# A change to a kernel

A Trainium2 kernel in raw Bass. Each change is traced through the code before it is run; then its result is given, and at the end why.

## The inputs

From the reference program:

~~~python
D_MODEL = 1024
BATCH = 1
SEQ = 512
DEPTH = 1
DEC_BATCH = 1
DEC_SEQ = 32
PAST_LEN = 512
CHUNK = 64
GDN_HEADS = 8
GDN_DK = 128
GDN_DV = 128
GDN_DIM = GDN_HEADS * GDN_DK
GDN_VDIM = GDN_HEADS * GDN_DV
QKV_DIM = 2 * GDN_DIM + GDN_VDIM
CONV_W = 4
LRU_WIDTH = D_MODEL
LRU_BLOCKS = 8
LRU_BW = LRU_WIDTH // LRU_BLOCKS
LRU_C = 8.0
V_END = QKV_DIM
Z_END = V_END + GDN_VDIM
B_END = Z_END + GDN_HEADS
A_END = B_END + GDN_HEADS
LX_END = A_END + LRU_WIDTH
IN_DIM = LX_END + LRU_WIDTH
MIX_DIM = GDN_VDIM + LRU_WIDTH
N_EXPERTS = 64
TOP_K = 8
N_GROUPS = 8
TOPK_GROUPS = 4
EXPERT_FF = 256
SHARED_FF = 256
ROUTED_SCALE = 2.5
MOE_BLOCK = 128
DN_ALPHA = (2.0 * DEPTH) ** 0.25
DN_BETA = (8.0 * DEPTH) ** -0.25
LN_EPS = 1e-5
RMS_EPS = 1e-6
kernel_name = 'hybrid_gdn_rglru_moe_stream_step'
~~~

The reference program's inputs, by name, type and shape:

~~~text
x_prompt: float32 [1, 512, 1024]
x_sample: float32 [1, 32, 1024]
state_gdn_conv: float32 [1, 1, 3, 3072]
state_gdn: float32 [1, 1, 8, 128, 128]
state_lru_conv: float32 [1, 1, 3, 1024]
state_lru: float32 [1, 1, 1024]
w_in: float32 [1, 1024, 6160]
gdn_conv_w: float32 [1, 4, 3072]
gdn_a_log: float32 [1, 8]
gdn_dt_bias: float32 [1, 8]
gdn_norm_w: float32 [1, 128]
lru_conv_w: float32 [1, 4, 1024]
lru_conv_b: float32 [1, 1024]
lru_wa: float32 [1, 8, 128, 128]
lru_ba: float32 [1, 1024]
lru_wx: float32 [1, 8, 128, 128]
lru_bx: float32 [1, 1024]
lru_lambda: float32 [1, 1024]
w_out: float32 [1, 2048, 1024]
ln1_g: float32 [1, 1024]
ln1_b: float32 [1, 1024]
router_w: float32 [1, 1024, 64]
router_bias: float32 [1, 64]
exp_w_gate: float32 [1, 64, 1024, 256]
exp_w_up: float32 [1, 64, 1024, 256]
exp_w_down: float32 [1, 64, 256, 1024]
sh_w_gate: float32 [1, 1024, 256]
sh_w_up: float32 [1, 1024, 256]
sh_w_down: float32 [1, 256, 1024]
ln2_g: float32 [1, 1024]
ln2_b: float32 [1, 1024]
~~~

## The kernel

This version passes the check below. Parts that the changes do not touch are left out, as marked.

~~~python
import functools
from contextlib import ExitStack
import numpy as np
import concourse.bass as bass
from concourse import mybir
F32 = mybir.dt.float32
BF16 = mybir.dt.bfloat16
I32 = mybir.dt.int32
U32 = mybir.dt.uint32
F32R = mybir.dt.float32r
ALU = mybir.AluOpType
ACT = mybir.ActivationFunctionType
AX = mybir.AxisListType
P = 128
D = 1024
# ... lines 16 to 18 left out
DC = D // P
TILES = SEQ // P
# ... lines 21 to 27 left out
TW = S0 + DEC + 1
HALF = TW // 2
RW = TW + GAP
NE = 64
TOPK = 8
NG = 8
TOPG = 4
GE = NE // NG
FF = 256
# ... lines 37 to 42 stand in the diff
ALPHA = 2.0 ** 0.25
LN_EPS = 1e-5
RMS_EPS = 1e-6
# ... lines 46 to 50 left out
for _name, _n in (("ident", P), ("tri", P), ("before", P), ("ones", P), ("experts", NE), ("valid", TILES + 1), ("row", 1), ("ln_eps", 1), ("over", TILES + 1),
# ... lines 52 to 65 left out
    def __init__(self, engine, sem, base=0):
        self.engine, self.sem, self.n, self.base = engine, sem, 0, base
# ... lines 68 to 73 left out
    def link(self, instruction):
        self.done(instruction).wait()
# ... lines 76 to 79 left out
        at, n = self.table[name]
# ... lines 81 to 99 left out
class Memory:
    def __init__(self, nc, ctx):
# ... lines 102 to 107 left out
        self.ids = self.sbuf(ctx, "slot_ids", NE * 4, U32)
# ... lines 109 to 111 left out
        self.sums = [*(self.carve(self.kept_wide, D * i, D) for i in range(TILES)), self.carve(self.kept_rows, 0, D)]
        self.sums_begun = [ctx.enter_context(nc.semaphore(f"residual_{n}_loaded")) for n in range(TILES + 1)]
        self.norm_loaded = ctx.enter_context(nc.semaphore("last_norm_loaded"))
        self.w_out_begun = ctx.enter_context(nc.semaphore("w_out_first_loaded"))
        self.cleared = ctx.enter_context(nc.semaphore("table_cleared"))
        self.bank = [ctx.enter_context(nc.psum_tensor(f"bank{i}", [P, 512], F32)) for i in range(8)]
    def sbuf(self, ctx, name, words, dt=F32):
        return ctx.enter_context(self.nc.sbuf_tensor(name, [P, words], dt))
# ... lines 120 to 128 left out
    def shared_weights(self, ctx):
# ... lines 130 to 134 left out
        self.rows = [self.carve(self.zt, D * i, D) for i in range(ROWS)]
        self.rows_gathered = [ctx.enter_context(self.nc.semaphore(f"rows_gathered_{i}")) for i in range(ROWS)]
        self.gu_loaded, self.dn_loaded = ([ctx.enter_context(self.nc.semaphore(f"expert_{n}_loaded_{i}"))
                                           for i in range(RAW)] for n in ("gate_up", "down"))
# ... lines 139 to 145 left out
def projection_stage(nc, mem, dram):
    with ExitStack() as ctx:
        def sem(name):
            return ctx.enter_context(nc.semaphore(name))
        C, PR = mem.consts, mem.params
        carve = mem.carve
        def take(name, *dims, dt=F32):
            return carve(mem.sbuf(ctx, name, int(np.prod(dims)), dt), 0, *dims)
        w_raw = [carve(mem.w_out_first, DC * P * i, DC, P) for i in range(2)]
        w_hi = [take(f"w_hi{i}", DC, P, dt=F32R) for i in range(2)]
        w_lo = [take(f"w_lo{i}", DC, P, dt=F32R) for i in range(2)]
        x_hi, x_lo = take("x_hi", DC, TW, dt=F32R), take("x_lo", DC, TW, dt=F32R)
        t_r = carve(mem.kept_wide, 0, DC, TW)
        raw = [carve(mem.kept_rows, RW * i, RW) for i in range(4)]
        conv = [take(f"conv{i}", TW) for i in range(2)]
# ... lines 161 to 163 left out
        x_t, mult = zt, zt
# ... lines 165 to 182 left out
        s_xhi, s_xlo = sem("x_hi_ready"), sem("x_lo_ready")
# ... lines 184 to 200 left out
        empty = mem.ids[:, :].bitcast(F32).rearrange("p (e c) -> p e c", c=4)
        block = ctx.enter_context(nc.Block())
        @block.sync
        def _(sp):
# ... lines 205 to 212 left out
            for half in range(2):
                ks = slice(4 * half, 4 * half + 4)
# ... lines 215 to 224 left out
            for chunk in range(TILES + 1):
                sp.dma_start(table[chunk], mem.ids[:, :]).then_inc(mem.cleared, 16)
# ... lines 227 to 239 left out
        def project(pe, n, j, first=False):
# ... lines 241 to 244 left out
            for half in range(2):
                out = mem.bank[2 * (j % 2) + half][:, 0:HALF]
                at = slice(half * HALF, (half + 1) * HALF)
                for k in range(DC):
                    if isinstance(n, int) and n == 0 and half == 0:
                        pe.wait_ge(s_xlo, k + 1)
                    nc.tensor.matmul(out, wh[:, k, :], x_hi[:, k, at], start=(k == 0), stop=False)
# ... lines 252 to 308 left out
        def _(act):
# ... lines 310 to 345 left out
            for k in range(DC):
                act.wait_ge(s_x[k // 4], 16)
                nc.scalar.activation(x_hi[:, k, :], x_t[:, k, :], ACT.Copy).then_inc(s_xhi, 1)
# ... lines 349 to 398 left out
        def _(dve):
            steps = Steps(dve, s_v)
            def split(m):
                if m < NCH:
                    dve.wait_ge(s_whi, m + 1)
                    nc.vector.tensor_tensor(w_lo[m % 2], w_raw[m % 2], w_hi[m % 2], ALU.subtract).then_inc(s_wlo, 1)
# ... lines 405 to 449 left out
            for k in range(DC):
                dve.wait_ge(s_xhi, k + 1)
                nc.vector.tensor_tensor(x_lo[:, k, :], x_t[:, k, :], x_hi[:, k, :], ALU.subtract).then_inc(s_xlo, 1)
# ... lines 453 to 513 left out
def delta_rule_stage(nc, mem, dram, spent):
    with ExitStack() as ctx:
        def sem(name):
            return ctx.enter_context(nc.semaphore(name))
        C, PR = mem.consts, mem.params
# ... lines 519 to 553 left out
        s_xt, s_xc = sem("inverse_turned"), sem("inverse_ready")
# ... lines 555 to 606 left out
        def _(pe):
            def sums(t):
# ... lines 609 to 645 left out
            def with_k(t, which, first_bank, read, done):
                w = tiles[t][2]
                k, other = columns(t)[1], columns(t)[which]
# ... lines 649 to 669 left out
                            last = nc.tensor.transpose(out, left, C("ident")[0:w, 0:w])
# ... lines 671 to 681 left out
                            last = nc.tensor.transpose(out, left, C("ident")[0:w, 0:w])
                    last.then_inc(s_px, 1)
            def turn_inverse(t, level):
                w = tiles[t][2]
                xt = x_inv_t[t % 2]
                for q, _ in pairs:
# ... lines 688 to 691 left out
                    last.then_inc(s_xt, 1)
# ... lines 693 to 850 left out
        def _(act):
# ... lines 852 to 875 left out
            def decays(t):
                w = tiles[t][2]
                for g, hs in groups:
# ... lines 879 to 881 left out
                    for h in range(4):
                        rows = in_bank(row_banks(t) + g, w, w)[:, h, :] if t < TILES else few(6, 0)[:, 4 * g + h, :]
# ... lines 884 to 913 left out
            def copy_inverse(t, level):
                w = tiles[t][2]
                for q, hs in pairs:
                    act.wait_ge(s_xt, turned_steps(t, level, q))
# ... lines 918 to 945 left out
        def _(pool):
# ... lines 947 to 969 left out
            def log_decays(t):
# ... lines 971 to 973 left out
                pool.tensor_tensor(rg[0:w, :, 0:w], C("tri")[0:w, 0:w].unsqueeze(1).to_broadcast([w, H, w]),
                                   g_[0:w, t, :].unsqueeze(2).to_broadcast([w, H, w]), ALU.mult).then_inc(s_rg, 1)
# ... lines 976 to 1003 left out
        def _(dve):
# ... lines 1005 to 1045 left out
            def decayed_few(part, out, ready, done):
# ... lines 1047 to 1049 left out
                factor = norm[factor_set(TILES)][0:DEC, H:2 * H].unsqueeze(2).to_broadcast([DEC, H, DEC])
                nc.vector.tensor_tensor(out[0:DEC], out[0:DEC], factor, ALU.mult).then_inc(done, 2)
            def few_step(n):
# ... lines 1053 to 1058 left out
                if n % 2 == 0:
# ... lines 1060 to 1063 left out
                    if not level:
                        dve.wait_ge(s_p_few, 1)
                        nc.vector.tensor_tensor(x_inv_few[0:DEC], eye_few, joined_few[0:DEC], ALU.subtract)
                else:
                    dve.wait_ge(s_px_few, level + 1)
                    if 0 < level < levels_few - 1:
                        nc.vector.tensor_tensor(x_inv_few[0:DEC], x_inv_few[0:DEC], few(7, 0), ALU.subtract)
                    nc.vector.tensor_tensor(x_inv_t_few[0:DEC], x_inv_t_few[0:DEC] if level else eye_few, few(7, 1),
                                            ALU.subtract).then_inc(s_x_few, 1)
# ... lines 1073 to 1088 left out
            def join(t, level):
                w = tiles[t][2]
                xt = x_inv_t[t % 2]
                eye = C("ident")[0:w, 0:w].unsqueeze(1).to_broadcast([w, 2, w])
# ... lines 1093 to 1098 left out
                for q, hs in pairs:
                    if not level:
                        dve.wait_ge(s_p, inverse_steps(t, level, q))
                        nc.vector.tensor_tensor(x_inv[0:w, hs, 0:w], eye, joined[0:w, hs, 0:w], ALU.subtract)
                    dve.wait_ge(s_px, inverse_steps(t, level, q))
                    nc.vector.tensor_tensor(xt[0:w, hs, 0:w], xt[0:w, hs, 0:w] if level else eye,
                                            inverse_bank(t, q, w), ALU.subtract).then_inc(s_x, 1)
# ... lines 1106 to 1139 left out
            def scale_o(t):
                w, out = tiles[t][2], of_state(t)[3]
                nc.vector.tensor_tensor(out[0:w], out[0:w], o_rs[t // TILES][0:w].unsqueeze(2).to_broadcast([w, H, P]),
# ... lines 1143 to 1149 left out
            nc.vector.tensor_tensor(egd, gtot, gsum, ALU.subtract).then_inc(s_left, 1)
            nc.vector.tensor_copy(ident_b[:, :], C("ident"))
            nc.vector.tensor_copy(future_b[:, :].rearrange("p (h i) -> p h i", h=4),
                                  mem.delta_consts("future").unsqueeze(1).to_broadcast([P, 4, P])).then_inc(s_setup, 1)
# ... lines 1154 to 1187 left out
ROWS = 3
# ... lines 1189 to 1197 left out
def read_tokens(pool, dram, into, index):
    return pool.indirect_dma_start(out=into, out_offset=None, in_=dram["h1"],
                                   in_offset=bass.IndirectOffsetOnAxis(ap=index, axis=0),
                                   bounds_check=T - 1, oob_is_err=False)
class Routing:
    def __init__(self, mem):
        at = 0
        def take(*dims):
            nonlocal at
            view = mem.carve(mem.routing, at, *dims)
            at += int(np.prod(dims))
            return view
        self.chosen = mem.carve(mem.chosen, 0, TILES + 1, NE)
        self.ids = mem.carve(mem.ids, 0, NE, 4)
        self.extra_expert, self.extra_chunk = (take(P).bitcast(I32) for _ in range(2))
        self.n_extra = take(2).bitcast(I32)
        self.count, self.n, self.upto, self.first, self.begun = (take(NE) for _ in range(5))
        self.over = take(NE, TILES)
        self.extra_col = take(2)
def layer_norm(nc, steps, x, stats, gain, bias):
    for i in range(2):
        last = nc.vector.bn_stats(stats[:, 6 * i:6 * i + 6], x[:, 512 * i:512 * i + 512])
    steps.link(last)
    steps.link(nc.vector.bn_aggr(stats[:, 12:14], stats[:, 0:12]))
    steps.done(nc.vector.scalar_tensor_tensor(x, x, stats[:, 12:13], gain, ALU.subtract, ALU.mult))
# ... lines 1223 to 1228 left out
def mixing_stage(nc, mem, dram, route, spent, ctx, work):
    def sem(name):
        return ctx.enter_context(nc.semaphore(name))
    C, PR = mem.consts, mem.params
# ... lines 1233 to 1239 left out
    at = 0
    def take(*dims):
        nonlocal at
        view = carve(work, at, *dims)
        at += int(np.prod(dims))
        return view
    w_gu, h1_t, ln = take(DC, 2 * FF), take(DC, TW), take(2, D)
    w_dn, w_router = carve(mem.states, 0, FC, D), take(DC, NE)
    state = [carve(mem.states, H * P * i, H, P) for i in range(2)]
    mixed = h1_t
    act_g, hidden_t = [take(TW - 2 * P) for _ in range(2)], take(FC, TW)
    stats, biased, masked = take(32), take(NE), take(NE)
    scores = [take(NE) for _ in range(2)]
    best, group, group_best, group_f = take(NG, 8), take(NG), take(NG), take(NG)
    group_i, top_i = take(8).bitcast(U32), take(8).bitcast(U32)
    group_eq, group_on, penalty, top_v, total = take(NG, TOPG), take(NG), take(NG), take(8), take(2)
    expert, weight, rank = take(TOPK), take(TOPK), take(TOPK)
    hot, hot_s = take(TOPK, NE), take(TOPK, NE)
    entry_f = take(TILES + 1, TOPK, 4)
# ... lines 1259 to 1264 stand in the diff
    s_sh, s_ln, s_dnw = sem("shared_loaded"), sem("norm_loaded"), sem("shared_down_loaded")
    s_state, s_stored = sem("last_states_ready"), sem("states_stored")
    s_x = [sem(f"x_loaded_{t}") for t in range(TILES + 1)]
    s_copied, s_turned = sem("mix_copied"), sem("mix_turned")
    s_mix, s_x1, s_h1, s_ht, s_htr = sem("mixed"), sem("mix_read"), sem("h1_ready"), sem("h1_transposed"), sem("h1_t_ready")
    s_scored, s_sc, s_gu, s_g, s_hid = (sem("scores_ready"), sem("scores_read"), sem("shared_up"),
                                        sem("shared_gate_ready"), sem("shared_hidden"))
    s_dn, s_acc = sem("shared_down"), sem("residual_ready")
    s_h1out = [sem(f"h1_stored_{t}") for t in range(TILES + 1)]
# ... lines 1274 to 1279 stand in the diff
        return slice(tiles[t][1], tiles[t][1] + tiles[t][2])
    def group_columns(g):
        return slice(2 * P, TW - 1) if g == 0 else slice(0, 2 * P)
    def down_pair(i):
        return (4, 0, 4, 2, 4)[i]
    def sync(sp):
# ... lines 1286 to 1304 left out
        def store_h1(i):
            t, w = ORDER[i], tiles[ORDER[i]][2]
            sp.wait_ge(s_h1, i + 1)
            sp.dma_start(dram["h1"][P * t:P * t + w, :], h1[t][0:w]).then_inc(s_h1out[t], 16)
        for i in range(len(GROUPS[0])):
            store_h1(i)
        sp.wait_ge(s_mix, 2 * DC)
# ... lines 1312 to 1314 left out
            store_h1(i)
        for i, t in enumerate(ORDER):
# ... lines 1317 to 1323 stand in the diff
                if n >= 2:
                    pe.wait_ge(s_copied, n - 1)
# ... lines 1326 to 1332 left out
            if fs[-1] == 2 * DC - 1:
                last.then_inc(s_mix, 1)
        def turn_mixed(i):
# ... lines 1336 to 1339 left out
            for d in range(DC):
                last = nc.tensor.transpose(mem.bank[2 + d // 4][0:w, P * (d % 4):P * (d % 4) + P],
                                           mixed[:, d, columns(t)], C("ident"))
            last.then_inc(s_turned, 1)
        def turn_h1(i):
# ... lines 1345 to 1350 left out
            for k in range(DC):
                last = nc.tensor.transpose(mem.bank[4 + k // 4][:, P * (k % 4):P * (k % 4) + w],
                                           h1[t][0:w, P * k:P * k + P], C("ident")[0:w, 0:w])
# ... lines 1354 to 1365 left out
        def ranks(i):
# ... lines 1367 to 1369 left out
            for other in range(i + 1):
                last = nc.tensor.matmul(mem.bank[7][:, 0:NE], before_b[:, :] if other == i else ones_b[:, :],
                                        route.chosen[:, ORDER[other], :], start=(other == 0), stop=(other == i))
# ... lines 1373 to 1389 left out
        def shared_down(i):
# ... lines 1391 to 1395 left out
            elif i in (2, 4):
                pe.wait_ge(s_acc, i - 1)
# ... lines 1398 to 1401 left out
            last.then_inc(s_dn, 1)
        def count():
            pe.wait_ge(s_sc, TILES + 1)
            for t in range(TILES + 1):
# ... lines 1406 to 1413 stand in the diff
            last.then_inc(s_extra_row, 1)
        halves = (range(0, DC), range(DC, 2 * DC))
# ... lines 1416 to 1455 left out
        ranks(4)
        count()
# ... lines 1458 to 1465 stand in the diff
            cols = group_columns(g)
            act.wait_ge(s_mix, n + 1)
            nc.scalar.activation(mixed[:, d, cols], mem.bank[d % 2][:, 0:cols.stop - cols.start], ACT.Copy)\
# ... lines 1469 to 1510 left out
        gate(2)
        gate(3)
# ... lines 1513 to 1524 stand in the diff
            sc, bi, ma = scores[i % 2][0:w], biased[0:w], masked[0:w]
            experts = C("experts")[0:w]
# ... lines 1527 to 1535 left out
            steps.link(nc.vector.tensor_tensor(
                group_eq[0:w], experts[:, 0:NG].unsqueeze(2).to_broadcast([w, NG, TOPG]),
                group_f[0:w, 0:TOPG].unsqueeze(1).to_broadcast([w, NG, TOPG]), ALU.is_equal))
# ... lines 1539 to 1541 left out
            steps.link(nc.vector.tensor_tensor(by_group[1], by_group[0],
                                               group_on[0:w].unsqueeze(2).to_broadcast([w, NG, GE]), ALU.mult))
            steps.link(nc.vector.tensor_tensor(by_group[1], by_group[1],
                                               penalty[0:w].unsqueeze(2).to_broadcast([w, NG, GE]), ALU.add))
# ... lines 1546 to 1548 left out
            steps.link(nc.vector.tensor_tensor(
                hot[0:w], experts.unsqueeze(1).to_broadcast([w, TOPK, NE]),
                expert[0:w].unsqueeze(2).to_broadcast([w, TOPK, NE]), ALU.is_equal))
            steps.link(nc.vector.tensor_reduce(ma, hot[0:w].rearrange("p j e -> p e j"), AX.X, ALU.add))
            nc.vector.tensor_copy(route.chosen[0:w, t, :], ma).then_inc(s_sel, 1)
            steps.link(nc.vector.tensor_tensor(hot_s[0:w], hot[0:w], sc.unsqueeze(1).to_broadcast([w, TOPK, NE]),
# ... lines 1555 to 1557 left out
            steps.link(nc.vector.reciprocal(total[0:w, 1:2], total[0:w, 0:1]))
            steps.link(nc.vector.tensor_scalar(entry_f[0:w, t, :, 2], weight[0:w], total[0:w, 1:2],
                                               SCALE, ALU.mult, ALU.mult))
# ... lines 1561 to 1572 stand in the diff
            dve.wait_ge(s_turned, i + 1)
            for n in range(2):
                half = h1[t][0:w, 512 * n:512 * n + 512]
# ... lines 1576 to 1579 left out
        def shared_hidden(u):
            cols = group_columns(u // FC)
            dve.wait_ge(s_g, u + 1)
            dve.wait_ge(s_gu, 2 * u + 2)
            nc.vector.tensor_tensor(hidden_t[:, u % FC, cols], act_g[u % 2][:, 0:cols.stop - cols.start],
                                    mem.bank[2 * (u % 2) + 1][:, 0:cols.stop - cols.start], ALU.mult)\
                .then_inc(s_hid, 1)
        def add_shared(i):
            t, w = ORDER[i], tiles[ORDER[i]][2]
            dve.wait_ge(s_dn, i + 1)
            dve.wait_ge(s_h1out[t], 16)
# ... lines 1591 to 1594 left out
            last.then_inc(s_acc, 1)
        def list_extra():
            r = route
            dve.wait_ge(s_count, 1)
            steps.link(nc.vector.tensor_copy(r.count, mem.bank[6][:, NE:2 * NE]))
            steps.link(nc.vector.tensor_tensor(r.over, r.count.unsqueeze(2).to_broadcast([P, NE, TILES]),
                                               C("over")[:, 1:].unsqueeze(1).to_broadcast([P, NE, TILES]), ALU.is_gt))
            steps.link(nc.vector.tensor_reduce(r.n, r.over, AX.X, ALU.add))
# ... lines 1603 to 1605 left out
            steps.link(nc.vector.tensor_tensor(r.first, r.upto, r.n, ALU.subtract))
            steps.link(nc.vector.tensor_scalar(r.n, r.upto, C("row"), None, ALU.is_le))
            steps.link(nc.vector.tensor_reduce(r.extra_col[:, 0:1], r.n, AX.X, ALU.add))
            steps.link(nc.vector.tensor_scalar(r.extra_col[:, 0:1], r.extra_col[:, 0:1], NE - 1.0, None, ALU.min))
            steps.link(nc.vector.tensor_scalar(r.begun, r.first, C("row"), None, ALU.is_le))
            steps.link(nc.vector.tensor_tensor(r.begun, r.begun, r.first, ALU.mult))
            steps.link(nc.vector.tensor_reduce(r.extra_col[:, 1:2], r.begun, AX.X, ALU.max))
            steps.link(nc.vector.scalar_tensor_tensor(r.extra_col[:, 1:2], C("row"), 1.0, r.extra_col[:, 1:2],
                                                      ALU.add, ALU.subtract))
            nc.vector.tensor_scalar(r.extra_col[:, 1:2], r.extra_col[:, 1:2], float(TILES), None, ALU.min)\
                .then_inc(s_extra, 1)
        for i, bank in enumerate((6, 4)):
# ... lines 1618 to 1635 left out
        shared_hidden(0)
        choose(3)
        place(3)
        shared_hidden(1)
# ... lines 1640 to 1651 stand in the diff
    def gpsimd(pool):
        pool.sem_clear(spent)
# ... lines 1654 to 1659 stand in the diff
                                        out_offset=bass.IndirectOffsetOnAxis(ap=dest[0:w, t, j:j + 1], axis=0),
                                        in_=entry[0:w, t, j, :], in_offset=None, bounds_check=RANKS * NE - 1,
                                        oob_is_err=False).then_inc(s_listed, 16)
# ... lines 1663 to 1676 stand in the diff
    C = mem.consts
    carve = mem.carve
    def take(name, *dims, dt=F32):
        return carve(mem.sbuf(ctx, name, int(np.prod(dims)), dt), 0, *dims)
    w_gu, w_dn = mem.w_gu, mem.w_dn
    w_hi, w_lo, x_hi, x_lo = [], [], [], []
    for i in range(2):
        w_hi.append(take(f"gate_up_hi{i}", W_GU, dt=F32R))
        w_lo.append(take(f"gate_up_lo{i}", W_GU, dt=F32R))
        x_hi.append(take(f"rows_hi{i}", DC, P, dt=F32R))
        x_lo.append(take(f"rows_lo{i}", DC, P, dt=F32R))
    rows = mem.rows
    act_g, hidden = (carve(mem.zt, D * ROWS + FF * i, FF) for i in range(2))
    hidden_t = carve(mem.zt, D * ROWS + 2 * FF, FC, P)
    y = [carve(mem.lru, D * i, D) for i in range(Y_ROWS)]
    x_t = carve(rows[1], 0, DC, P)
    extra_ids = ctx.enter_context(nc.sbuf_tensor("extra_ids", [P, 4], U32))
    ids = route.ids
    weight = mem.ids[:, :].bitcast(F32).rearrange("p (e c) -> p e c", c=4)
    extra_weight = extra_ids[:, 2:3].bitcast(F32)
    s_gu_w, s_dn_w = mem.gu_loaded, mem.dn_loaded
    s_whi, s_wlo = sem("weights_hi_ready"), sem("weights_lo_ready")
    s_rows = mem.rows_gathered
    s_xt, s_xhi, s_xlo = sem("row_halves_transposed"), sem("row_halves_hi_ready"), sem("row_halves_lo_ready")
# ... lines 1701 to 1705 left out
                                               sem("extra_rows_transposed"), sem("extra_rows_t_ready"))
    s_xgu, s_xg, s_xhid, s_xhdt, s_xhdr = (sem("extra_up_ready"), sem("extra_gate_ready"), sem("extra_hidden_ready"),
                                           sem("extra_hidden_transposed"), sem("extra_hidden_t_ready"))
# ... lines 1709 to 1714 stand in the diff
    def extra_blocks(engine, body, n=None):
        if n is None:
            n = extra_count(engine)
# ... lines 1718 to 1727 left out
    def in_fours(bank):
        return bank[:, :].rearrange("p (k i) -> p k i", k=4)
# ... lines 1730 to 1735 left out
    def split_first_lo(q):
        nc.vector.wait_ge(s_whi, q + 1)
        nc.vector.tensor_tensor(quarter(w_lo[0], q), quarter(w_gu[0], q), quarter(w_hi[0], q),
                                ALU.subtract).then_inc(s_wlo, 1)
    def sync(sp):
# ... lines 1741 to 1748 left out
        def load_residual(n):
            t, _, w, _, _ = combine_order()[n]
            sp.dma_start(mem.sums[n][0:w], dram["residual"][P * t:P * t + w, :]).then_inc(mem.sums_begun[n], 16)
# ... lines 1752 to 1759 left out
        def extra(i):
            e = sp.value_load(route.extra_expert[0:1, bass.ds(i, 1)], min_val=0, max_val=NE - 1)
            c = sp.value_load(route.extra_chunk[0:1, bass.ds(i, 1)], min_val=1, max_val=TILES)
# ... lines 1763 to 1770 left out
        extra_blocks(sp, extra)
    def gpsimd(pool):
# ... lines 1773 to 1776 left out
        def gather(b):
            if b >= NE:
                return
            pool.wait_ge(s_xt, 2 * (b - ROWS) + 2)
            read_tokens(pool, dram, rows[b % ROWS], ids[:, b, 0:1]).then_inc(s_rows[b % ROWS], 16)
        def scatter(b):
            pool.wait_ge(s_y0, b + 1)
            pool.wait_ge(s_y1, b + 1)
            write_rows(y[b % Y_ROWS], ids[:, b, 1:2]).then_inc(s_out[b % Y_ROWS], 16)
        for b in range(ROWS, 2 * ROWS):
            gather(b)
        for b in range(NE):
            scatter(b)
            gather(b + 2 * ROWS)
# ... lines 1791 to 1794 left out
        def extra(i):
            pool.wait_ge(s_xload, i * 48 + 48)
            pool.sem_inc(mem.passed, 1)
            read_tokens(pool, dram, rows[0], extra_ids[:, 0:1]).then_inc(s_xrows, 16)
            pool.wait_ge(s_xy0, i + 1)
            pool.sem_inc(mem.passed, 1)
            pool.wait_ge(s_xy1, i + 1)
            pool.sem_inc(mem.passed, 1)
            write_rows(y[0], extra_ids[:, 1:2]).then_inc(s_xout, 16)
# ... lines 1804 to 1823 stand in the diff
                pe.wait_ge(s_hid, b - 1)
            for k in range(DC):
                if b == 0 and k % 2 == 0:
# ... lines 1827 to 1832 stand in the diff
                last = nc.tensor.matmul(out, x_lo[i][:, k, :], w_hi[i][:, at], start=False, stop=(k == DC - 1))
            last.then_inc(s_gu, 1)
        def transpose_hidden(b):
# ... lines 1836 to 1838 left out
            for c in range(FC):
                last = nc.tensor.transpose(mem.bank[6][:, P * c:P * c + P], hidden[:, P * c:P * c + P], C("ident"))
            last.then_inc(s_hdt, 1)
        def down(b):
            pe.wait_ge(s_hdr, b + 1)
            pe.wait_ge(s_dn_w[b % RAW], 16 * (b // RAW + 1))
            for n, (read, done) in enumerate(((s_y0, s_dn0), (s_y1, s_dn1))):
                if b:
                    pe.wait_ge(read, b)
                for c in range(FC):
                    last = nc.tensor.matmul(mem.bank[4 + n][:, :], hidden_t[:, c, :],
# ... lines 1850 to 1860 stand in the diff
        down(NE - 1)
        def extra(i):
            pe.wait_ge(s_xrows, i * 16 + 16)
            pe.sem_inc(mem.passed, 1)
            for h in range(2):
                for k in range(4):
                    at = P * (4 * h + k)
                    last = nc.tensor.transpose(mem.bank[h][:, P * k:P * k + P], rows[0][:, at:at + P], C("ident"))
# ... lines 1869 to 1877 left out
            for c in range(FC):
                last = nc.tensor.transpose(mem.bank[6][:, P * c:P * c + P], hidden[:, P * c:P * c + P], C("ident"))
# ... lines 1880 to 1887 left out
        extra_blocks(pe, extra)
    def scalar(act):
# ... lines 1890 to 1897 left out
        def read_rows(b):
# ... lines 1899 to 1902 left out
            for h in range(2):
                act.wait_ge(s_xt, 2 * b + h + 1)
                nc.scalar.activation(x_hi[b % 2][:, 4 * h:4 * h + 4, :], in_fours(mem.bank[h]), ACT.Copy)\
                    .then_inc(s_xhi, 1)
        def write_y(b):
            act.wait_ge(s_dn0, b + 1)
            if b >= Y_ROWS:
                act.wait_ge(s_out[b % Y_ROWS], 16 * (b // Y_ROWS))
# ... lines 1911 to 1919 stand in the diff
                act.wait_ge(s_hid, b)
            nc.scalar.activation(act_g, mem.bank[2 + b % 2][:, 0:FF], ACT.Silu).then_inc(s_g, 1)
# ... lines 1922 to 1927 left out
        def extra(i):
            act.wait_ge(s_xrt, i + 1)
            act.sem_inc(mem.passed, 1)
            for h in range(2):
                last = nc.scalar.activation(x_t[:, 4 * h:4 * h + 4, :], in_fours(mem.bank[h]), ACT.Copy)
# ... lines 1933 to 1939 left out
        extra_blocks(act, extra)
    def vector(dve):
        def split(b, u):
            if b >= NE:
                return
# ... lines 1945 to 1966 stand in the diff
            dve.wait_ge(s_g, b + 1)
            if b:
                dve.wait_ge(s_hdt, b)
            nc.vector.tensor_tensor(hidden, act_g, mem.bank[2 + b % 2][:, FF:2 * FF], ALU.mult).then_inc(s_hid, 1)
            split_rows(b + 1)
# ... lines 1972 to 1981 left out
        def extra(i):
# ... lines 1983 to 1989 left out
            dve.wait_ge(s_xdn, i + 1)
            dve.sem_inc(mem.passed, 1)
# ... lines 1992 to 1998 stand in the diff
            mixing = mixing_stage(nc, mem, dram, route, spent, ctx, work)
        experts = expert_stage(nc, mem, dram, route, ctx, mixing)
        block = ctx.enter_context(nc.Block())
        @block.sync
        def _(sp):
            mixing["sync"](sp)
# ... lines 2005 to 2011 stand in the diff
            mixing["scalar"](act, experts["first_hi"])
# ... lines 2013 to 2019 stand in the diff
            mixing["gpsimd"](pool)
            experts["gpsimd"](pool)
def combine_stage(nc, mem, dram, route):
    with ExitStack() as ctx:
        def sem(name):
            return ctx.enter_context(nc.semaphore(name))
        def take(name, *dims):
            return mem.carve(mem.sbuf(ctx, name, int(np.prod(dims))), 0, *dims)
        C = mem.consts
        n_got, last_n = 4, TILES
        got = [take(f"expert_rows{i}", TOPK, D) for i in range(n_got)]
        acc = mem.sums
        dense = got[0][:, 0:2, :]
        ln = mem.carve(mem.w_out_first, 0, 2, D)
        stats = [take(f"stats{i}", 32) for i in range(TILES + 1)]
# ... lines 2035 to 2037 left out
        s_ln, s_acc = mem.norm_loaded, mem.sums_begun
# ... lines 2039 to 2069 left out
        def _(pe):
# ... lines 2071 to 2076 left out
            for n, (_, _, w, _, _) in enumerate(order):
# ... lines 2078 to 2083 left out
                for j in range(by_tensor[n]):
                    wait_piece(pe, n, j)
                    for c in range(2):
                        last = nc.tensor.matmul(mem.bank[2 * (n % 4) + c][0:w, :], C("ident")[0:w, 0:w],
# ... lines 2088 to 2097 left out
        def _(dve):
            steps = Steps(dve, s_v)
            for n, (_, _, w, _, _) in enumerate(order):
                rows, a, st = got[n % n_got], acc[n][0:w], stats[n][0:w]
                final = n == last_n
                def add_row(j):
                    wait_piece(dve, n, j)
                    steps.link(nc.vector.tensor_tensor(a, a, rows[0:w, j, :], ALU.add))
                dve.wait_ge(s_acc[n], 16)
# ... lines 2107 to 2109 left out
                for c in range(2):
                    at = slice(512 * c, 512 * c + 512)
# ... lines 2112 to 2116 left out
                for c in range(2):
                    at = slice(512 * c, 512 * c + 512)
                    if final:
                        steps.link(nc.vector.tensor_tensor(a[:, at], a[:, at], rows[0:w, TOPK - 1, at], ALU.add))
# ... lines 2121 to 2126 left out
                steps.done(nc.vector.scalar_tensor_tensor(a, a, st[:, 12:13], ln[0:w, 0, :], ALU.subtract, ALU.mult))
# ... lines 2128 to 2130 left out
                if final:
                    for c in range(2):
                        at = slice(512 * c, 512 * c + 512)
# ... lines 2134 to 2137 left out
def build(nc, dram):
    with ExitStack() as ctx:
        dram = dict(dram, h1=nc.dram_tensor("h1_rows", (T, D), F32, kind="Internal").ap(),
                    residual=nc.dram_tensor("residual_rows", (T, D), F32, kind="Internal").ap(),
                    slots=nc.dram_tensor("slot_table", (RANKS * NE, 4), U32, kind="Internal").ap(),
                    expert_rows=nc.dram_tensor("expert_rows", (T * TOPK, D), F32, kind="Internal").ap())
        mem = Memory(nc, ctx)
        route = Routing(mem)
        with ExitStack() as front:
# ... lines 2147 to 2152 left out
            mixing_and_experts(nc, mem, dram, route, spent)
        combine_stage(nc, mem, dram, route)
def constant_tables():
# ... lines 2156 to 2158 left out
        at, n = table[name]
        out[:, at:at + n] = value
    p, q = np.arange(P)[:, None], np.arange(P)[None, :]
    put("ident", p == q)
# ... lines 2163 to 2167 left out
    put("experts", np.arange(NE)[None, :])
    t = np.arange(TILES + 1)[None, :]
    put("valid", (p + P * t) < T)
    put("row", p)
    put("ln_eps", LN_EPS)
    put("over", P * t)
# ... lines 2174 to 2180 left out
def kernel(**inputs):
# ... lines 2182 to 2186 left out
    def rows(a):
# ... lines 2188 to 2201 left out
    params = np.concatenate([
# ... lines 2203 to 2206 left out
        rows(x["gdn_dt_bias"][0]), rows(x["gdn_a_log"][0]), x["gdn_norm_w"][0].reshape(P, 1),
        rows(x["router_bias"][0]),
# ... lines 2209 to 2214 left out
    s_dn = x["sh_w_down"][0].reshape(FC, P, D).transpose(1, 0, 2)
    w_sh = np.concatenate([s_gu.reshape(P, -1), s_dn.reshape(P, -1)], 1)
    consts, delta_consts = constant_tables()
    ins = {
# ... lines 2219 to 2221 left out
        "norms": np.stack([rows(x[n][0]) for n in ("ln1_g", "ln1_b", "ln2_g", "ln2_b")], 1),
# ... lines 2223 to 2229 left out
    dram = {}
    for name, a in ins.items():
        dram[name] = nc.dram_tensor(f"in_{name}", a.shape, mybir.dt.from_np(a.dtype), kind="ExternalInput").ap()
    for name, shape in outs.items():
        dram[name] = nc.dram_tensor(f"out_{name}", shape, F32, kind="ExternalOutput").ap()
    build(nc, dram)
    got = run_bass_kernel_spmd(nc, [{f"in_{k}": v for k, v in ins.items()}], core_ids=[0]).results[0]
    y, tails, states, last = (got[f"out_{n}"] for n in outs)
# ... lines 2238 to 2244 left out
~~~

## The check

Each version is built for the chip and then run in the instruction-level simulator with its race detector on. The run must end, and the outputs must be finite and agree with the reference within bounds. A version can fail by a data race, a semaphore race, a deadlock, NaN or inf, wrong values, a read of memory that it has not written, or a refusal by the build. The simulator fills memory that was never written with NaN and refuses most reads of bytes that still belong to an earlier tile.

## Change 1, to the kernel above

~~~diff
--- before.py
+++ after.py
@@ -37,6 +37,7 @@
 FC = FF // P
 T = SEQ + DEC
 RANKS = (TILES + 1) * P
+NO_TOKEN = 4096.0
 EXTRA = T * TOPK // (P + 1) + 1
 NO_ROW = 1e9
 SCALE = 2.5
@@ -1259,6 +1260,11 @@
     entry = entry_f.bitcast(U32)
     dest = take(TILES + 1, TOPK).bitcast(U32)
     h1 = [take(D) for _ in range(TILES + 1)]
+    first_rank, first_at = take(ROWS), take(ROWS, 2 * (TILES + 1))
+    first_hot = take(ROWS * (TILES + 1) * P // 2).bitcast(BF16).rearrange("p (e c s) -> p e c s", e=ROWS,
+                                                                          c=2 * (TILES + 1))
+    token_parts = take(TILES + 1).bitcast(BF16).rearrange("p (t c) -> p t c", c=2)
+    first_ids = take(ROWS).bitcast(U32)
     assert at <= n_work
     before_b, ones_b = (keep.enter_context(nc.sbuf_tensor(n, [P, P], BF16)) for n in ("before_bf16", "ones_bf16"))
     s_w = [sem(f"w_out_loaded_{i}") for i in range(5)]
@@ -1274,6 +1280,8 @@
     s_accout = sem("residual_stored")
     s_sel, s_rank, s_placed, s_count = sem("chosen_ready"), sem("ranks_ready"), sem("entries_placed"), sem("experts_counted")
     s_extra, s_extra_row, s_v = sem("extra_blocks"), sem("extra_blocks_rows"), sem("mix_vector_steps")
+    s_first_at = sem("first_ranks_ready")
+    s_first_hot, s_first_sum, s_first_ids = sem("first_slots_marked"), sem("first_tokens_summed"), sem("first_ids_ready")
     s_listed, s_ids, s_extra_listed = sem("entries_listed"), sem("slot_ids_loaded"), sem("extra_blocks_listed")
     tiles = token_tiles()
     def columns(t):
@@ -1317,7 +1325,7 @@
             w = tiles[t][2]
             sp.wait_ge(s_acc, i + 1)
             sp.dma_start(dram["residual"][P * t:P * t + w, :], h1[t][0:w]).then_inc(s_accout, 16)
-    def tensor(pe):
+    def tensor(pe, turn_first_rows):
         def mix(g, d, fs):
             n, cols = DC * g + d, group_columns(g)
             if fs[0] == 0:
@@ -1406,8 +1414,17 @@
                 last = nc.tensor.matmul(mem.bank[6][:, NE:2 * NE], ones_b[:, :], route.chosen[:, t, :],
                                         start=(t == 0), stop=(t == TILES))
             last.then_inc(s_count, 1)
+        def first_tokens():
+            pe.wait_ge(s_first_hot, 1)
+            for e in range(ROWS):
+                for t in range(TILES + 1):
+                    last = nc.tensor.matmul(mem.bank[7][:, NE + 2 * e:NE + 2 * e + 2],
+                                            first_hot[:, e, 2 * t:2 * t + 2, :].rearrange("p c s -> p (c s)"),
+                                            token_parts[:, t, :], start=(t == 0), stop=(t == TILES))
+            last.then_inc(s_first_sum, 1)
         def extra_rows():
             pe.wait_ge(s_extra, 1)
+            pe.wait_ge(s_first_ids, 1)
             for i in range(2):
                 last = nc.tensor.matmul(mem.bank[7][0:1, 2 * P + P * i:3 * P + P * i], route.extra_col[:, i:i + 1],
                                         C("ident"), start=True, stop=True)
@@ -1458,8 +1475,12 @@
         shared_up(3, 1)
         for i in range(TILES + 1):
             shared_down(i)
+            if i == 0:
+                first_tokens()
             if i == 3:
                 extra_rows()
+                pe.wait_ge(s_acc, 2)
+                turn_first_rows()
     def scalar(act, split_first):
         def copy_mixed(n):
             g, d = n // DC, n % DC
@@ -1513,12 +1534,15 @@
         act.wait_ge(s_gu, 4 * FC)
         for q in range(4):
             split_first(q)
-    def vector(dve, split_first):
+    def vector(dve, split_first, split_first_rows):
         steps = Steps(dve, s_v)
         nc.vector.tensor_copy(before_b[:, :], C("before"))
         nc.vector.tensor_copy(ones_b[:, :], C("ones"))
         steps.link(nc.vector.memset(route.chosen, 0.0))
         steps.link(nc.vector.tensor_copy(entry.rearrange("p t j c -> p (t j c)"), C("entries")))
+        nc.vector.tensor_copy(token_parts[:, :, 0], C("row").to_broadcast([P, TILES + 1]))
+        nc.vector.tensor_scalar(token_parts[:, :, 1], C("over"), -NO_TOKEN, None, ALU.add)
+        steps.link(nc.vector.memset(first_at, -NO_TOKEN))
         def choose(i):
             t, w = ORDER[i], tiles[ORDER[i]][2]
             dve.wait_ge(s_sc, i + 1)
@@ -1561,12 +1585,29 @@
         def place(i):
             t, w = ORDER[i], tiles[ORDER[i]][2]
             dve.wait_ge(s_rank, i + 1)
+            steps.link(nc.vector.scalar_tensor_tensor(first_rank[0:w], mem.bank[7][0:w, 0:ROWS], 1.0,
+                                                      masked[0:w, 0:ROWS], ALU.add, ALU.mult))
+            for c in range(2):
+                nc.vector.tensor_scalar(first_at[0:w, :, 2 * t + c], first_rank[0:w], -1.0 - NE * c, None, ALU.add)\
+                    .then_inc(s_first_at, 1)
             steps.link(nc.vector.tensor_tensor(
                 hot_s[0:w], hot[0:w], mem.bank[7][0:w, 0:NE].unsqueeze(1).to_broadcast([w, TOPK, NE]), ALU.mult))
             steps.link(nc.vector.tensor_reduce(rank[0:w], hot_s[0:w], AX.X, ALU.add))
             nc.vector.scalar_tensor_tensor(dest[0:w, t, :], rank[0:w], float(NE), expert[0:w], ALU.mult, ALU.add)\
                 .then_inc(s_placed, 1)
             dve.wait_ge(s_placed, i + 1)
+        def mark_first():
+            dve.wait_ge(s_first_at, 2 * TILES + 2)
+            for e in range(ROWS):
+                last = nc.vector.tensor_tensor(
+                    first_hot[:, e], C("experts").unsqueeze(1).to_broadcast([P, 2 * (TILES + 1), NE]),
+                    first_at[:, e, :].unsqueeze(2).to_broadcast([P, 2 * (TILES + 1), NE]), ALU.is_equal)
+            last.then_inc(s_first_hot, 1)
+        def list_first():
+            dve.wait_ge(s_first_sum, 1)
+            sums = mem.bank[7][:, NE:NE + 2 * ROWS].rearrange("p (e c) -> p e c", c=2)
+            steps.link(nc.vector.tensor_scalar(first_rank, sums[:, :, 0], NO_TOKEN, None, ALU.add))
+            nc.vector.tensor_tensor(first_ids, first_rank, sums[:, :, 1], ALU.add).then_inc(s_first_ids, 1)
         def normalise(i):
             t, w = ORDER[i], tiles[ORDER[i]][2]
             dve.wait_ge(s_x[t], 16)
@@ -1640,12 +1681,16 @@
         choose(4)
         shared_hidden(2)
         place(4)
+        mark_first()
+        shared_hidden(3)
+        list_first()
         list_extra()
-        shared_hidden(3)
         for i in range(TILES + 1):
             add_shared(i)
             if i < TILES:
                 split_first(i)
+            if i == TILES - 1:
+                split_first_rows()
         dve.wait_ge(s_extra_row, 1)
         nc.vector.tensor_copy(route.extra_expert[0:1, :], mem.bank[7][0:1, 2 * P:3 * P])
         nc.vector.tensor_copy(route.extra_chunk[0:1, :], mem.bank[7][0:1, 3 * P:4 * P]).then_inc(s_extra_listed, 1)
@@ -1654,6 +1699,13 @@
         pool.wait_ge(mem.cleared, 16 * (TILES + 1))
         for i, t in enumerate(ORDER):
             w = tiles[t][2]
+            if i == TILES:
+                for other in range(TILES + 1):
+                    pool.wait_ge(s_h1out[other], 16)
+                pool.wait_ge(s_mix, 2 * DC)
+                pool.wait_ge(s_first_ids, 1)
+                for b in range(ROWS):
+                    read_tokens(pool, dram, mem.rows[b], first_ids[:, b:b + 1]).then_inc(mem.rows_gathered[b], 16)
             pool.wait_ge(s_placed, i + 1)
             for j in range(TOPK):
                 pool.indirect_dma_start(out=dram["slots"],
@@ -1663,14 +1715,9 @@
         pool.wait_ge(s_listed, 16 * TOPK * (TILES + 1))
         pool.dma_start(mem.ids[:, :], dram["slots"].rearrange("(c p e) w -> c p (e w)", p=P, e=NE)[0])\
             .then_inc(s_ids, 16)
-        for t in range(TILES + 1):
-            pool.wait_ge(s_h1out[t], 16)
-        pool.wait_ge(s_mix, 2 * DC)
         pool.wait_ge(s_ids, 16)
-        for b in range(ROWS):
-            read_tokens(pool, dram, mem.rows[b], route.ids[:, b, 0:1]).then_inc(mem.rows_gathered[b], 16)
     return dict(sync=sync, tensor=tensor, scalar=scalar, vector=vector, gpsimd=gpsimd, read=s_acc, stored=s_accout,
-                extra=s_extra_listed)
+                extra=s_extra_listed, ids=s_ids, down=s_dn)
 def expert_stage(nc, mem, dram, route, ctx, mixed):
     def sem(name):
         return ctx.enter_context(nc.semaphore(name))
@@ -1709,6 +1756,7 @@
     s_xdn, s_xy0, s_xy1, s_xout = (sem("extra_down_ready"), sem("extra_y_left_ready"), sem("extra_y_right_ready"),
                                    sem("extra_y_stored"))
     s_mixed_read, s_mixed_stored, s_extra_listed = mixed["read"], mixed["stored"], mixed["extra"]
+    s_mixed_down, s_ids = mixed["down"], mixed["ids"]
     def extra_count(engine):
         engine.wait_ge(s_extra_listed, 1)
         return engine.value_load(route.n_extra[0:1, 0:1], min_val=0, max_val=EXTRA)
@@ -1804,20 +1852,30 @@
             pool.wait_ge(s_xout, i * 16 + 16)
             pool.sem_inc(s_xfree, 1)
         extra_blocks(pool, extra, n_extra)
+    def transpose_rows(b):
+        if b == NE:
+            return
+        nc.tensor.wait_ge(s_rows[b % ROWS], 16 * (b // ROWS + 1))
+        if b:
+            nc.tensor.wait_ge(s_xlo, 2 * b)
+        for h in range(2):
+            for k in range(4):
+                at = P * (4 * h + k)
+                last = nc.tensor.transpose(mem.bank[h][:, P * k:P * k + P], rows[b % ROWS][:, at:at + P], C("ident"))
+            last.then_inc(s_xt, 1)
+    def split_rows(b):
+        if b >= NE:
+            return
+        for h in range(2):
+            nc.vector.wait_ge(s_xhi, 2 * b + h + 1)
+            at = slice(4 * h, 4 * h + 4)
+            nc.vector.tensor_tensor(x_lo[b % 2][:, at, :], in_fours(mem.bank[h]), x_hi[b % 2][:, at, :],
+                                    ALU.subtract).then_inc(s_xlo, 1)
     def tensor(pe):
-        def transpose_rows(b):
-            if b == NE:
-                return
-            pe.wait_ge(s_rows[b % ROWS], 16 * (b // ROWS + 1))
-            if b:
-                pe.wait_ge(s_xlo, 2 * b)
-            for h in range(2):
-                for k in range(4):
-                    at = P * (4 * h + k)
-                    last = nc.tensor.transpose(mem.bank[h][:, P * k:P * k + P], rows[b % ROWS][:, at:at + P], C("ident"))
-                last.then_inc(s_xt, 1)
         def up(b):
             i = b % 2
+            if b == 0:
+                pe.wait_ge(s_mixed_read, TILES)
             out = mem.bank[2 + i][:, :]
             pe.wait_ge(s_xlo, 2 * b + 2)
             if b >= 2:
@@ -1827,6 +1885,8 @@
                     pe.wait_ge(s_wlo, k // 2 + 1)
                 elif k % 4 == 0:
                     pe.wait_ge(s_wlo, splits(b - 1) + k // 4 + 1)
+                if b == 0 and k == DC // 2:
+                    transpose_rows(1)
                 at = slice(512 * k, 512 * k + 512)
                 nc.tensor.matmul(out, x_hi[i][:, k, :], w_hi[i][:, at], start=(k == 0), stop=False)
                 nc.tensor.matmul(out, x_hi[i][:, k, :], w_lo[i][:, at], start=False, stop=False)
@@ -1850,11 +1910,12 @@
                                             w_dn[b % RAW][:, c, 512 * n:512 * n + 512],
                                             start=(c == 0), stop=(c == FC - 1))
                 last.then_inc(done, 1)
-        transpose_rows(0)
-        pe.wait_ge(s_mixed_read, TILES + 1)
         for b in range(NE):
             up(b)
-            transpose_rows(b + 1)
+            if b:
+                transpose_rows(b + 1)
+            else:
+                pe.wait_ge(s_mixed_read, TILES + 1)
             if b:
                 down(b - 1)
             transpose_hidden(b)
@@ -1911,9 +1972,11 @@
             nc.scalar.activation(y[b % Y_ROWS][:, 0:512], mem.bank[4][:, :], ACT.Copy, scale=weight[:, b, 2:3])\
                 .then_inc(s_y0, 1)
         read_rows(0)
+        act.wait_ge(s_mixed_down, TILES + 1)
         for u in range(2):
             split(1, u)
         act.wait_ge(s_mixed_stored, 16 * (TILES + 1))
+        act.wait_ge(s_ids, 16)
         for b in range(NE):
             act.wait_ge(s_gu, b + 1)
             if b:
@@ -1945,22 +2008,14 @@
             dve.wait_ge(s_whi, splits(b - 1) + u + 1)
             nc.vector.tensor_tensor(half(w_lo[b % 2], u), half(w_gu[b % RAW], u), half(w_hi[b % 2], u),
                                     ALU.subtract).then_inc(s_wlo, 1)
-        def split_rows(b):
-            if b >= NE:
-                return
-            for h in range(2):
-                dve.wait_ge(s_xhi, 2 * b + h + 1)
-                at = slice(4 * h, 4 * h + 4)
-                nc.vector.tensor_tensor(x_lo[b % 2][:, at, :], in_fours(mem.bank[h]), x_hi[b % 2][:, at, :],
-                                        ALU.subtract).then_inc(s_xlo, 1)
         def write_y(b):
             dve.wait_ge(s_dn1, b + 1)
             if b >= Y_ROWS:
                 dve.wait_ge(s_out[b % Y_ROWS], 16 * (b // Y_ROWS))
             nc.vector.tensor_scalar(y[b % Y_ROWS][:, 512:D], mem.bank[5][:, :], weight[:, b, 2:3], None, ALU.mult)\
                 .then_inc(s_y1, 1)
-        split_rows(0)
         dve.wait_ge(s_mixed_stored, 16 * (TILES + 1))
+        dve.wait_ge(s_ids, 16)
         for u in range(2):
             split(1, u)
         for b in range(NE):
@@ -1992,7 +2047,7 @@
             nc.vector.tensor_scalar(y[0][:, 512:D], mem.bank[5][:, :], extra_weight, None, ALU.mult).then_inc(s_xy1, 1)
         extra_blocks(dve, extra)
     return dict(sync=sync, tensor=tensor, scalar=scalar, vector=vector, gpsimd=gpsimd, first_hi=split_first_hi,
-                first_lo=split_first_lo)
+                first_lo=split_first_lo, turn_first_rows=lambda: transpose_rows(0), split_first_rows=lambda: split_rows(0))
 def mixing_and_experts(nc, mem, dram, route, spent):
     with ExitStack() as ctx:
         with ExitStack() as work:
@@ -2005,7 +2060,7 @@
             experts["sync"](sp)
         @block.tensor
         def _(pe):
-            mixing["tensor"](pe)
+            mixing["tensor"](pe, experts["turn_first_rows"])
             experts["tensor"](pe)
         @block.scalar
         def _(act):
@@ -2013,7 +2068,7 @@
             experts["scalar"](act)
         @block.vector
         def _(dve):
-            mixing["vector"](dve, experts["first_lo"])
+            mixing["vector"](dve, experts["first_lo"], experts["split_first_rows"])
             experts["vector"](dve)
         @block.gpsimd
         def _(pool):
~~~

### Trace

1. Hunks in order.
 - `NO_TOKEN = 4096.0`.
 - Work region gains `first_rank`, `first_at`, `first_hot`, `token_parts`, `first_ids`: 3+30+960+5+3 = 1001 words.
 - Four semaphores: `s_first_at`, `s_first_hot`, `s_first_sum`, `s_first_ids`.
 - TensorE: `first_tokens` (bank 7, columns 64 to 69), a wait in `extra_rows`, and `turn_first_rows` after `shared_down(3)`.
 - VectorE: constants, marks in `place`, `mark_first`, `list_first`, and `split_first_rows` before `add_shared(4)`.
 - GpSimd: gathers for experts 0 to 2 move before the last tile's scatters; the old gathers after `s_ids` go.
 - Experts: `transpose_rows` and `split_rows` hoisted; `up(0)` waits `s_mixed_read` 4 and turns rows 1 at k = 4; ScalarE and VectorE gain waits on `s_ids`, ScalarE one on `s_mixed_down`.

2. Are the new ids the right values? `first_rank = (bank7 + 1) * masked`, where `masked` holds the 0/1 choice. Then `first_at` is rank for c = 0 and rank−64 for c = 1, or −1 and −65 if not chosen. Matching 0..63 places a token at c·64+s = rank. `first_hot` is 960 words = 1920 bf16 = 3·10·64. Rows above w of the short tile stay at −4096. Sums are p and 128t−4096; p ≤ 127 and −4096, −3968, … −3584 are exact in bf16. Adding 4096 gives p+128t. An empty slot gives 4096, over `T - 1` = 543, so it is skipped. Values hold.

3. Are the small writes ordered? `first_at` is set by a linked memset; each `place` increments `s_first_at` twice, so five trips give 10, and `mark_first` waits `2 * TILES + 2` = 10. `first_rank` is linked before its readers. `token_parts` precedes a linked step on the same engine, and TensorE reads it after `s_first_hot`. Closed.

4. Bank 7: `place(4)` reads it before `s_first_hot` is raised, so `first_tokens` cannot collide with that read. Its three groups run one after another; a later start clears bits, not finished data. `list_first` reads after `s_first_sum`. `extra_rows` writes columns 256 and up after `s_first_ids`, raised by the second read's dependent op. Operands are bf16 against bf16, K=128, N=2. Each VectorE op has at most one PSUM input.

5. Deadlock? VectorE runs `place(4)`, `mark_first`, `shared_hidden(3)`, `list_first`, `list_extra`, then `add_shared`. TensorE passes `shared_down(0)`, `first_tokens`, then needs `s_extra`, `s_first_ids` and `s_acc` 2, all reachable. GpSimd at i = 4 needs `s_first_ids`, which does not need the last scatter. VectorE then stops in `split_rows(0)` for `s_xhi` 2; ScalarE gives it after `s_xt`, which TensorE gives before `shared_down(4)`. No cycle in the printed lines.

6. Banks 0 and 1: `shared_down(1)` uses pair 0, and its reader is `add_shared(1)`, so `pe.wait_ge(s_acc, 2)` covers `transpose_rows(0)`. Bank 2 belongs to `shared_down(3)`; `up(0)` waits 4. Banks 4 and 5 are covered by the wait for 5 before `down(0)`. `transpose_rows(1)` waits `s_xlo` 2. Clear.

7. SBUF reuse. `mixing_stage` sits inside `with ExitStack() as work:`, and `expert_stage` allocates after that stack closes. The experts' tensors therefore appear to take the mixing work region's place. Does each early expert write find its old occupant dead?
 The base allocations and S0 are in left-out lines. S0 = 515 fits `HALF = TW // 2` and `TW - 1`, giving TW = 548. Words from the work base: w_gu 0–4096, h1_t to 8480, ln to 10528, w_router to 11040, act_g to 11624, hidden_t to 12720, small tables and `hot`/`hot_s` to 14218, `entry_f` 14218–14378, dest to 14418, h1 to 19538, new to 20539.
 Experts, at 4096 for each weight half: w_hi0 0–4096, w_lo0 to 8192, x_hi0 to 9216, x_lo0 to 10240, w_hi1 to 14336, w_lo1 to 18432, x_hi1 and x_lo1 to 20480.
 The old order agrees with this map: ScalarE wrote w_hi1 before waiting `s_mixed_stored`, and w_hi1 ends below h1. With TW = 545 the numbers move by 36 words and the picture is the same.

8. x_hi0 and x_lo0 cover the h1_t tail and ln; ScalarE has passed `s_gu` 4·FC, and normalising is over. x_hi1 and x_lo1 cover h1 and `first_hot`; ScalarE's and VectorE's `s_mixed_stored` waits stand ahead of the block loop. `first_ids` at 20536 lies past x_lo1. These hold.

9. w_hi1 covers hidden_t; the new `act.wait_ge(s_mixed_down, TILES + 1)` covers its reading. It also covers words 14218–14336 of `entry_f`: tiles 0 to 2 whole and most of tile 3. Who reads `entry`? GpSimd scatters, `in_=entry[0:w, t, j, :]` with `.then_inc(s_listed, 16)`. Who waits for them? Only GpSimd, at `16 * TOPK * (TILES + 1)` = 640, before `s_ids`.
 Formerly the gathers followed `s_ids`, so rows, `s_xt` and hence ScalarE's `read_rows(0)` followed every scatter. Now the gathers come before the last tile's eight scatters, and `read_rows(0)` proves nothing of them. For tiles 0 to 3 in ORDER, issue precedes the gathers, but the Trainium skill's DMA page says completion of a later DMA does not order an earlier one without its semaphore.

10. Can another wait restore the order? ScalarE's lines are `read_rows(0)`, `act.wait_ge(s_mixed_down, TILES + 1)`, `split(1, u)` for u = 0, 1, and only then `s_mixed_stored` and `act.wait_ge(s_ids, 16)`. `s_mixed_down` comes from TensorE's `shared_down`, which does not depend on `s_listed`. `s_ids` is first exported in this change, and only the two printed waits use it. `read`, `stored` and `extra` derive from VectorE and SP. So `split(1, 1)` writes 12288–14336 while scatters may still read `entry`. VectorE, by contrast, waits `s_ids` before its split, which covers dest under w_lo1.

11. Space: `assert at <= n_work` now needs about 20539 words; `n_work` is in left-out lines, so it cannot be judged. Later gathers still use `ids` after `pool.wait_ge(s_ids, 16)`.

12. Weighing. Values, banks and waits of the new id path hold. The fault that remains is an unordered ScalarE write of w_hi[1] over `entry`, still read by slot-table scatters; it rests on the experts' tensors starting where the work region did, which the old waits support but no printed line proves. The unknown `n_work` is a smaller risk of refusal. The forecast is a data race.

Verdict before the run: it fails with a data race (chance of passing: 35 in 100).

### Result

The version failed with a data race.

~~~text
RaceCondition: Single-core race (core 0)
WRITE(gate_up_hi1) without proper synchronization with prior op READ(mixing_work) that updates entries_listed to 528, but this WRITE only waited on entries_listed >= 512. The prior op is SDMA packets on SWDGE queue 0 (qPoolDynamic) engines 0,1,2,3,4,5,6,7,8,9,10,11,12,13,14,15 (#35 on engine 0).
Prior Instruction I-13025 :  PL DMACopy out=[dt.uint32@slot_table_set:[[4, 40960], [1, 4]]] in=[dt.uint32@mixing_work_set+14250:[[20864, 128], [1, 4]], dt.uint32@mixing_work_set+14386:[[20864, 128], [1, 1]], R[Pool_val_40959_13023]] queue=qPoolDynamic mode=Copy oob_is_err=False cce_op=AluOpType.bypass single_packet=False ant_dge_precooked=False  update:S[entries_listed]+=16
Current Instruction I-10172 : ACT Activation out=[dt.float32r@gate_up_hi1_set+2048:[[4096, 128], [1, 2048]]] in=[dt.float32@kept_wide_set+2048:[[4384, 128], [1, 2048]], 0, 1, 0] func=ActivationFunctionType.Copy  update:S[weights_hi_ready]++1
Prior Instruction Traceback:
  File
~~~

## Trying a fix

Step 9 found it. The ScalarE write at `gate_up_hi1_set+2048` is `split(1, 1)`. The prior read, raising `entries_listed` to 528 = 33 * 16, is the last trip's first scatter; the write is ordered only after 512. ScalarE needs its `s_ids` wait before the splits, since `s_ids` follows all 640. VectorE already waits there.

~~~diff
--- before.py
+++ after.py
@@ -1974,8 +1974,8 @@
         read_rows(0)
         act.wait_ge(s_mixed_down, TILES + 1)
+        act.wait_ge(s_ids, 16)
         for u in range(2):
             split(1, u)
         act.wait_ge(s_mixed_stored, 16 * (TILES + 1))
-        act.wait_ge(s_ids, 16)
         for b in range(NE):
             act.wait_ge(s_gu, b + 1)
~~~

GpSimd issues the load behind `s_ids` only after `s_listed` reaches 640, so every read of `entry` ends before ScalarE writes `w_hi[1]`. The scatters and that load need `s_placed` and `s_first_ids`, both raised by VectorE before its `split_rows(0)`, so no new cycle shows. The later reads of `weight` stay behind the same wait. The row stride of 20864 words in the message holds the 20539 counted. What remains is another early overwrite, hidden by the first fault, in left-out lines. Chance of passing: 85 in 100.

The patched version passed the check.

The run shows that the race is gone and that the check finds no second fault behind it; the patched version was not run on a chip. The patch cures the fault: it moves one wait and changes no work. It gives up the overlap of ScalarE's `split(1, u)` with the last scatters and the slot-table load. The early gathers stay. VectorE's split already stood behind the same wait, so no other printed place needs mending.

## Why change 1 failed

The rule that a DMA's read must be over before its source bytes are overwritten comes from the message and from the completion semaphore of the Trainium skill's DMA page. Before change 1 the gathers followed `pool.wait_ge(s_ids, 16)`, so `read_rows(0)` came after every scatter. A chip could be harmed: a scatter could put weight bytes into the slot table (not run).

The trace in hindsight. The forecast was right. Step 9 decided it, with step 10 closing the other waits.

Step 9 goes wrong where it applies "completion of a later DMA does not order an earlier one" to the reads of the first four trips. Within one queue of one engine, a later packet's write comes after an earlier packet's read. The message credits 512, the first 32 scatters, likely on that ground, and reports a scatter of the last trip.

Step 10 is false in "only the two printed waits use it": `pool.wait_ge(s_ids, 16)` is a third.

Step 7's layout rested on left-out lines; the message bears it out where it can be checked: stride 4384 is 8 · 548, so TW is 548, and word 14250 is 14218 + 32, tile 1 of `entry`. Step 11's doubt also settles: stride 20864 exceeds 20539.

To carry over. When a DMA moves ahead of other DMAs or of the wait for them, list every write that relied on its completion to prove those DMAs done. Check that each such write, here one into a reused work region, is still ordered after their reads, by a wait of its own or through another chain.
